# A change to a kernel

A Trainium2 kernel in raw Bass for eight cores. Each change is traced through the code before it is run; then its result is given, and at the end why.

## The inputs

From the reference program:

~~~python
D_MODEL = 1024
BATCH = 4
SEQ = 4096
DEPTH = 1
CHUNK = 64
N_META = 16
Q_BLOCK = 128
D_CONV = 512
CONV_WIDTH = 31
N_HEADS = 8
QK_NOPE = 64
QK_ROPE = 32
V_HEAD = 64
D_ATTN = N_HEADS * V_HEAD
Q_LORA = 384
KV_LORA = 256
ROPE_THETA = 10000.0
D_MIX = D_CONV + D_ATTN
D_IN = 2 * D_CONV + Q_LORA + KV_LORA + QK_ROPE
D_FF = 2816
FFN_CONV_WIDTH = 3
EPS = 1e-6
NEG = -1e30
def setup_inputs(seed: int = 0) -> dict:
    key = jax.random.key(seed)
    ks = jax.random.split(key, 24)
    f32 = jnp.float32
    def nrm(k, shape, scale):
        return jax.random.normal(k, shape, f32) * scale
    def gain(k, shape):
        return 1.0 + 0.02 * jax.random.normal(k, shape, f32)
    L = DEPTH
    return {
        'x': jax.random.normal(ks[0], (BATCH, SEQ, D_MODEL), f32),
        'meta_tokens': nrm(ks[1], (N_META, D_MODEL), 1.0),
        'mix_norm_g': gain(ks[2], (L, D_MODEL)),
        'w_in': nrm(ks[3], (L, D_MODEL, D_IN), D_MODEL ** -0.5),
        'q_norm_g': gain(ks[4], (L, Q_LORA)),
        'w_uq': nrm(ks[5], (L, Q_LORA, N_HEADS * (QK_NOPE + QK_ROPE)), Q_LORA ** -0.5),
        'kv_norm_g': gain(ks[6], (L, KV_LORA)),
        'w_ukv': nrm(ks[7], (L, KV_LORA, N_HEADS * (QK_NOPE + V_HEAD)), KV_LORA ** -0.5),
        'conv_w': nrm(ks[8], (L, CONV_WIDTH, D_CONV), CONV_WIDTH ** -0.5),
        'conv_b': nrm(ks[9], (L, D_CONV), 0.02),
        'conv_ln_g': gain(ks[10], (L, D_CONV)),
        'conv_ln_b': nrm(ks[11], (L, D_CONV), 0.02),
        'conv_out_g': gain(ks[12], (L, D_CONV)),
        'attn_out_g': gain(ks[13], (L, D_ATTN)),
        'w_out': nrm(ks[14], (L, D_MIX, D_MODEL), D_MIX ** -0.5),
        'ffn_norm_g': gain(ks[15], (L, D_MODEL)),
        'w_ffn_up': nrm(ks[16], (L, D_MODEL, 2 * D_FF), D_MODEL ** -0.5),
        'ffn_conv_w': nrm(ks[17], (L, FFN_CONV_WIDTH, 2 * D_FF), FFN_CONV_WIDTH ** -0.5),
        'ffn_conv_b': nrm(ks[18], (L, 2 * D_FF), 0.02),
        'w_ffn_down': nrm(ks[19], (L, D_FF, D_MODEL), D_FF ** -0.5),
        'final_norm_g': gain(ks[20], (D_MODEL,)),
    }
~~~

## The kernel

This version passes the check below. Parts that the changes do not touch are left out, as marked.

~~~python
import numpy as np
import ml_dtypes
from contextlib import ExitStack
import concourse.bass as bass
import concourse.mybir as mybir
from concourse.bass_utils import run_bass_kernel_spmd
F32 = mybir.dt.float32
BF = mybir.dt.bfloat16
AF = mybir.ActivationFunctionType
ALU = mybir.AluOpType
D = 1024
NWIN = 2080
HALO = 32
# ... lines 14 to 19 stand in the diff
SCALE = 96 ** -0.5
NEGM = -30000.0
UPAD = 30
V_GOUT = 0
V_CW = 8
V_CB = V_CW + 124
V_LG = V_CB + 4
V_LB = V_LG + 4
# ... lines 28 to 34 stand in the diff
        self.lo = lo
        self.hi = hi
        self.n = 0
# ... lines 38 to 43 left out
    def up(self, name, shape, dt=F32):
        sz = self._size(shape, dt)
        off = self.lo
        self.lo += sz
        assert self.lo <= self.hi, ("SBUF overflow", name, self.lo, self.hi)
        self.n += 1
        return self.nc.alloc_sbuf_tensor_at("%s_%d" % (name, self.n), list(shape), dt, offset=off)
# ... lines 51 to 56 left out
def blocks_of(n, bs=128):
    return [(r, min(bs, n - r)) for r in range(0, n, bs)]
def build():
    nc = bass.Bass("TRN2", target_bir_lowering=False)
    es = ExitStack()
    def dram(name, shape, dt=F32, out=False):
        return nc.dram_tensor(name, list(shape), dt, kind="ExternalOutput" if out else "ExternalInput")
    xw_d = dram("xw", [NWIN, D])
# ... lines 65 to 70 left out
    maskq_d = dram("maskq", [9, NWIN], BF)
    ident_d = dram("ident", [128, 128], BF)
    vecs_d = dram("vecs", [128, NV])
    gin_d = dram("gin", [128, D])
    gq_d = dram("gq", [128, 384])
    gkv_d = dram("gkv", [128, 256])
    gffn_d = dram("gffn", [128, D])
    gfin_d = dram("gfin", [128, D])
    win_d = dram("win", [128, 8, 1696])
    wuq_d = dram("wuq", [128, 3, 768])
    wk_d = dram("wk", [128, 2, 512])
    wv_d = dram("wv", [128, 2, 512])
    wout_d = dram("wout", [128, 8, D])
# ... lines 84 to 101 stand in the diff
    ckvnT = A.up("ckvnT", [128, 2, NK], BF)
    krotT = A.up("krotT", [32, NK], BF)
    cqnT = A.up("cqnT", [128, 3, NWIN], BF)
# ... lines 105 to 107 left out
    mark_lat = A.lo
    diag = A.up("diag", [128, 4, 31, 128], BF)
    uT = A.up("uT", [128, 4, UPAD + NWIN], BF)
    mark1 = A.lo
    win = A.up("win", [128, 8, 1696], BF)
    gin = A.up("gin", [128, D])
# ... lines 114 to 118 left out
    junk = A.up("junk", [128, D], BF)
    junku = A.up("junku", [128, 384], BF)
    nbs = [A.up("nb%d" % i, [128, D], BF) for i in range(2)]
# ... lines 122 to 127 left out
    A.lo = mark1
    y_sb = A.up("y_sb", [128, 4, 512])
    ybf = A.up("ybf", [128, 4, 512], BF)
    ysq = A.up("ysq", [128, 4, 512], BF)
# ... lines 132 to 137 stand in the diff
    Vt = A.up("Vt", [128, 33, 8, 65], BF)
    KTs = [A.up("KT%d" % i, [128, NK], BF) for i in range(2)]
# ... lines 140 to 142 left out
    qbf = [A.up("qbf%d" % i, [128, 768], BF) for i in range(2)]
    csq3 = A.up("csq3", [128, 17, 128])
# ... lines 145 to 164 stand in the diff
    for g in range(4):
        for bi, (r0, nb) in enumerate(blocks_of(512)):
            B1.append((xp_d, g * 512 + r0, nb, r0, g, g * 512 + r0, None, g * 4 + bi, None))
    B1.append((meta_d, 0, NMETA, 0, 4, NPRE, None, 16, None))
    B1.append((xw_d, 0, HALO, 0, 5, None, 0, None, 0))
    for g in range(4):
        for bi, (r0, nb) in enumerate(blocks_of(512)):
            B1.append((xw_d, HALO + g * 512 + r0, nb, r0, 6 + g, KOWN + g * 512 + r0, HALO + g * 512 + r0,
# ... lines 173 to 191 left out
    GL = []
# ... lines 193 to 259 left out
        for (c0, n) in key_tiles:
# ... lines 261 to 285 left out
    for u, un in enumerate(U3):
# ... lines 287 to 293 left out
        if un[0] != "E":
            slot[u] = len(slot_user)
            slot_user.append(u)
# ... lines 297 to 302 left out
    s_ocp = sem("o_copied")
    s_orc = sem("o_reciprocal")
# ... lines 305 to 356 stand in the diff
        e.dma_start(gin[:], gin_d.ap()).then_inc(s_gains, 16)
        e.dma_start(gq[:], gq_d.ap()).then_inc(s_gains, 16)
# ... lines 359 to 361 left out
        for b, (src, row, nb, r0, g, kcol, wcol, ck, cq) in enumerate(B1):
            if b >= 3:
                e.wait_ge(s_nb, b - 2)
            e.dma_start(xts[b % 3][:nb], src.ap()[row:row + nb, :]).then_inc(s_x[b % 3], 16)
# ... lines 366 to 373 left out
        for n in range(16):
            if n >= 2:
                e.wait_ge(s_wout, n - 1)
            kc, hf = n // 2, n % 2
            e.dma_start(wstage[n % 2][:], wout_d.ap()[:, kc, hf * 512:(hf + 1) * 512]).then_inc(s_wst[n % 2], 16)
        for (s, v) in END3:
# ... lines 380 to 401 stand in the diff
            e.dma_start(wuq[:, kc, :], wuq_d.ap()[:, kc, :], max_dma_last_dim=8192).then_inc(s_w3, 16)
        for kc in range(2):
            e.dma_start(wk[:, kc, :], wk_d.ap()[:, kc, :], max_dma_last_dim=8192).then_inc(s_w3, 16)
            e.dma_start(wv[:, kc, :], wv_d.ap()[:, kc, :], max_dma_last_dim=8192).then_inc(s_w3, 16)
        for (s, v) in END1 + END2:
            e.wait_ge(s, v)
        e.memset(rden[:], 0.0).then_inc(s_mem3, 1)
# ... lines 409 to 429 stand in the diff
        for t in range(STEPS1):
            b = t - 7
            if 0 <= b < NB1:
                nb = B1[b][2]
                for n in units_of(b):
                    _, kind, k = U1[n]
# ... lines 436 to 439 left out
                    if kind == "kv":
                        e.transpose(psb[:, tb, 0:nb], latkv[k % 2][:nb, 0:128], ident[:nb, :nb])
                        e.transpose(psb[:, tb, 128:128 + nb], latkv[k % 2][:nb, 128:256], ident[:nb, :nb])
                        e.transpose(psb[0:32, tb, 256:256 + nb], krot_sb[k % 2][:nb, 0:32], ident[:nb, :nb]).then_inc(s_pltr, 1)
                    else:
                        e.transpose(psb[:, tb, 0:nb], latq[k % 2][:nb, 0:128], ident[:nb, :nb])
                        e.transpose(psb[:, tb, 128:128 + nb], latq[k % 2][:nb, 128:256], ident[:nb, :nb])
                        e.transpose(psb[:, tb, 256:256 + nb], latq[k % 2][:nb, 256:384], ident[:nb, :nb]).then_inc(s_pltr, 1)
            if t in glu_at:
                m = glu_at[t]
                g, i, wcol, ntok, _ = GL[m]
# ... lines 451 to 456 left out
                for kc in range(8):
                    mm = e.matmul(ps[:, 7, 0:ntok], win[:, kc, 512 + i * 128:512 + (i + 1) * 128], nT[:, kc, 0:ntok], start=(kc == 0), stop=(kc == 7))
                mm.then_inc(s_pglu, 1)
            b = t - 5
            if 0 <= b < NB1:
                nb, r0, g = B1[b][2], B1[b][3], B1[b][4]
# ... lines 463 to 488 left out
        for ti, (c0, n) in enumerate(C2):
# ... lines 490 to 510 left out
        for bi, (c0, nk) in enumerate(key_blocks):
# ... lines 512 to 540 left out
    def pe_stage3b(e):
# ... lines 542 to 545 left out
        for t in range(len(U3) + 11):
# ... lines 547 to 555 left out
            if u in gidx:
                _, h, qc, nq, grp, first, last = U3[u]
# ... lines 558 to 563 left out
                for i, (kc0, nk, K, bi, qo) in enumerate(grp):
                    mm = e.matmul(ps[0:65, 6, qo:nq], Vt[:nk, bi, h, :], PTs[g % 2][:nk, i, qo:nq],
                                  start=(first and i == 0), stop=(last and i == len(grp) - 1))
                mm.then_inc(s_pv, 1)
            u = t
            if u in slot:
                r = slot[u]
                b0 = 2 * (r % 3)
# ... lines 572 to 577 left out
                if u in kidx:
                    _, h, c0, n = U3[u]
                    for kc in range(2):
                        mm = e.matmul(ps[0:64, b0, 0:n], wk[:, kc, h * 64:(h + 1) * 64], ckvnT[:, kc, c0:c0 + n], start=(kc == 0), stop=(kc == 1))
                    mm.then_inc(s_pk, 1)
                else:
                    _, h, qc, nq, grp, first, last = U3[u]
                    if first:
                        e.wait_ge(s_kcp, 9 * (h + 1))
# ... lines 587 to 669 stand in the diff
            b = t - 8
            if 0 <= b < NB1:
                nb, kcol, wcol = B1[b][2], B1[b][5], B1[b][6]
                for n in units_of(b):
                    tb = 2 + n % 2
                    e.wait_ge(s_pltr, n + 1)
                    if U1[n][1] == "kv":
                        src = psb[:, tb, 0:256].rearrange("p (k t) -> p k t", k=2)[:, :, 0:nb]
                        e.activation(ckvnT[:, :, kcol:kcol + nb], src, AF.Copy)
                        e.activation(krotT[0:32, kcol:kcol + nb], psb[0:32, tb, 256:256 + nb], AF.Copy).then_inc(s_latT, 1)
                    else:
                        src = psb[:, tb, 0:384].rearrange("p (k t) -> p k t", k=3)[:, :, 0:nb]
                        e.activation(cqnT[:, :, wcol:wcol + nb], src, AF.Copy).then_inc(s_latT, 1)
# ... lines 683 to 690 left out
            if 0 <= b < NB1:
                nb = B1[b][2]
                for n in units_of(b):
                    w = 256 if U1[n][1] == "kv" else 384
                    e.wait_ge(s_plat, n + 1)
                    e.activation(junku[:nb, 0:w], ps[:nb, 4 + n % 2, 0:w], AF.Square, accum_out=statu[:nb, 3 * n + 0:3 * n + 1]).then_inc(s_usq, 1)
                    e.wait_ge(s_usq, n + 1)
                    e.activation(statu[:nb, 3 * n + 1:3 * n + 2], statu[:nb, 3 * n + 0:3 * n + 1], AF.Sqrt, bias=EPS, scale=1.0 / w).then_inc(s_urt, 1)
            b = t - 4
            if 0 <= b < NB1:
                nb, r0, g = B1[b][2], B1[b][3], B1[b][4]
# ... lines 702 to 718 left out
    def act_stage2(e):
# ... lines 720 to 722 left out
        for ti, (c0, n) in enumerate(C2):
# ... lines 724 to 739 left out
            for i in range(4):
                k = ti * 4 + i
                e.wait_ge(s_t2, k + 1)
                e.activation(swT[:, i, c0:c0 + n], tmp2[k % 2][:, 0:n], AF.Silu, bias=vecs[:, V_LB + i:V_LB + i + 1],
                             scale=vecs[:, V_LG + i:V_LG + i + 1]).then_inc(s_sw, 1)
    def act_stage3a(e):
# ... lines 746 to 748 left out
        for bi, (c0, nk) in enumerate(key_blocks):
            e.wait_ge(s_pv0, bi + 1)
            src = ps[:nk, 6 + bi % 2, :].rearrange("p (h d) -> p h d", h=8)
            e.activation(Vt[:nk, bi, :, 0:64], src, AF.Copy).then_inc(s_v, 1)
        for t in range(17 + 3):
            bi = t - 3
            if bi >= 0:
                c0, nb = win_blocks[bi]
                e.wait_ge(s_pqt, bi + 1)
                src = psb[0:96, 4 + bi % 2, :].rearrange("p (h t) -> p h t", h=8)[:, :, 0:nb]
                e.activation(QT[0:96, :, c0:c0 + nb], src, AF.Copy).then_inc(s_qt, 1)
            bi = t - 1
            if 0 <= bi < 17:
                c0, nb = win_blocks[bi]
                for half in range(2):
                    e.wait_ge(s_pq, 2 * bi + half + 1)
                    if bi >= 2:
                        e.wait_ge(s_pqt, bi - 1)
                    src = ps[:nb, 2 * (bi % 2) + half, 0:384].rearrange("p (h d) -> p h d", h=4)
                    dst = qbf[bi % 2][:nb, half * 384:(half + 1) * 384].rearrange("p (h d) -> p h d", h=4)
                    e.activation(dst[:, :, 0:64], src[:, :, 0:64], AF.Copy).then_inc(s_qn, 1)
    def act_stage3b(e):
        for u, un in enumerate(U3):
            if un[0] != "G":
                continue
            _, h, qc, nq, grp, first, last = un
            g = gidx[u]
            gs, nk, qo = len(grp), grp[0][1], grp[0][4]
            b0 = 2 * (slot[u] % 3)
            e.wait_ge(s_qk, g + 1)
# ... lines 779 to 852 stand in the diff
        e.wait_ge(s_ident, 16)
        glu_at = {gl[4] + 1: m for m, gl in enumerate(GL)}
        for t in range(STEPS1):
            if t in glu_at:
                m = glu_at[t]
                g, i, wcol, ntok, _ = GL[m]
                e.wait_ge(s_sig, m + 1)
                e.tensor_tensor(uT[:, i, UPAD + wcol:UPAD + wcol + ntok], ps[:, 6, 0:ntok], sig_sb[m % 2][:, 0:ntok], ALU.mult).then_inc(s_glu, 1)
            b = t - 6
            if 0 <= b < NB1:
                nb, ck, cq = B1[b][2], B1[b][7], B1[b][8]
                for n in units_of(b):
                    _, kind, k = U1[n]
                    bank = 4 + n % 2
                    e.wait_ge(s_urt, n + 1)
                    e.reciprocal(statu[:nb, 3 * n + 2:3 * n + 3], statu[:nb, 3 * n + 1:3 * n + 2]).then_inc(s_urc, 1)
                    e.wait_ge(s_urc, n + 1)
                    if kind == "kv":
# ... lines 871 to 877 left out
                        e.tensor_tensor(rtmp[:nb, 0, :], x1, cos, ALU.mult).then_inc(s_rope, 1)
                        e.tensor_tensor(rtmp[:nb, 1, :], x2, sin, ALU.mult).then_inc(s_rope, 1)
                        e.wait_ge(s_rope, 6 * k + 2)
                        e.tensor_tensor(kr[:nb, 0:16], rtmp[:nb, 0, :], rtmp[:nb, 1, :], ALU.subtract).then_inc(s_rope, 1)
                        e.tensor_tensor(rtmp[:nb, 2, :], x2, cos, ALU.mult).then_inc(s_rope, 1)
                        e.tensor_tensor(rtmp[:nb, 3, :], x1, sin, ALU.mult).then_inc(s_rope, 1)
                        e.wait_ge(s_rope, 6 * k + 5)
                        e.tensor_tensor(kr[:nb, 16:32], rtmp[:nb, 2, :], rtmp[:nb, 3, :], ALU.add).then_inc(s_rope, 1)
# ... lines 886 to 909 left out
        for ti, (c0, n) in enumerate(C2):
# ... lines 911 to 933 left out
    def dve_stage3a(e):
# ... lines 935 to 941 left out
        for bi in range(17):
            c0, nb = win_blocks[bi]
            for half in range(2):
# ... lines 945 to 960 left out
                e.tensor_tensor(dst[:, :, 80:96], t[2], t[3], ALU.add).then_inc(s_qr, 1)
    def dve_stage3b(e):
        for t in range(len(U3) + 11):
            u = t - 10
            if u in eidx:
                _, h, qc, nq = U3[u]
# ... lines 967 to 969 left out
                e.tensor_tensor(oT[po:po + 64, h // 2, qc:qc + nq], osbs[n % 2][0:64, 0:nq], ps[0:64, 7, 0:nq], ALU.mult).then_inc(s_omul, 1)
            u = t - 5
            if u in eidx:
                _, h, qc, nq = U3[u]
# ... lines 974 to 979 left out
                e.reciprocal(rden[64:65, 0:nq], osbs[n % 2][64:65, 0:nq]).then_inc(s_orc, 1)
            u = t - 4
            if u in eidx:
                _, h, qc, nq = U3[u]
                n = eidx[u]
                e.wait_ge(s_pv, sum(1 for x in gidx if x < u))
# ... lines 986 to 989 left out
            if u in kidx:
                _, h, c0, n = U3[u]
                e.wait_ge(s_pk, kidx[u] + 1)
# ... lines 993 to 1083 stand in the diff
        block.tensor(pe_program)
        block.scalar(act_program)
        block.vector(dve_program)
# ... lines 1087 to 1090 left out
def _prep_shared(inp):
# ... lines 1092 to 1094 left out
    sh["ident"] = np.eye(128, dtype=np.float32).astype(ml_dtypes.bfloat16)
    vecs = np.zeros((128, NV), np.float32)
# ... lines 1097 to 1119 left out
    wup = f(inp["w_ffn_up"])[0].reshape(8, 128, 2, 22, 128)
# ... lines 1121 to 1191 left out
~~~

## The check

Each version is built for the chip and then run in the instruction-level simulator with its race detector on. The run must end, and the outputs must be finite and agree with the reference within bounds. A version can fail by a data race, a semaphore race, a deadlock, NaN or inf, wrong values, a read of memory that it has not written, or a refusal by the build. The simulator fills memory that was never written with NaN and refuses most reads of bytes that still belong to an earlier tile.

## Change 1, to the kernel above

~~~diff
--- before.py
+++ after.py
@@ -14,6 +14,8 @@
 NOWN = 2048
 NPRE = 2048
 NMETA = 16
+SEG = 512
+SEGW = SEG + 2
 NK = NPRE + NMETA + NOWN
 KOWN = NPRE + NMETA
 EPS = 1e-6
@@ -28,7 +30,6 @@
 V_FW = V_LB + 4
 V_FB = V_FW + 132
 NV = V_FB + 44
-FFN_MACROS = [[(32, 510), (542, 173)], [(715, 510), (1225, 173)], [(1398, 510), (1908, 172)]]
 class Arena:
     def __init__(self, nc, lo=16512, hi=229344):
         self.nc = nc
@@ -84,18 +85,21 @@
     wup_d = dram("wup", [22, 128, 8, 256])
     wdn_d = dram("wdn", [128, 22, D])
     out_d = dram("out", [NOWN, D], out=True)
+    h1_d = nc.dram_tensor("h1_spill", [NOWN, D], F32, kind="Internal")
     A = Arena(nc)
     ident = A.up("ident", [128, 128], BF)
     onesm = A.up("onesm", [128, 128], BF)
     onecol = A.up("onecol", [128, 1], BF)
     onesf = A.up("onesf", [128, 64], F32)
     vecs = A.up("vecs", [128, NV])
-    swT = A.up("swT", [128, 4, NWIN], BF)
     stat1 = A.up("stat1", [128, 34 * 3])
     statu = A.up("statu", [128, 50 * 3])
     statc = A.up("statc", [128, 18 * 6])
     statf = A.up("statf", [128, 18 * 3])
     statd = A.up("statd", [128, 18 * 3])
+    mhalf = A.up("mhalf", [128, 4])
+    mark_swT = A.lo
+    swT = A.up("swT", [128, 4, NWIN], BF)
     ps = es.enter_context(nc.psum_tensor("ps", [128, 8, 512], F32))
     psb = ps.bitcast(BF)
     mark_persist = A.lo
@@ -132,6 +136,7 @@
     stat = A.up("stat", [128, 3, 512])
     tmp2 = [A.up("tmp2_%d" % i, [128, 512]) for i in range(2)]
     A.lo = mark_lat
+    top_hi = A.hi
     wout = A.down("wout", [128, 8, D], BF)
     oT = A.down("oT", [128, 4, NWIN], BF)
     QT = A.up("QT", [128, 8, NWIN], BF)
@@ -145,20 +150,29 @@
     rt3 = A.up("rt3", [128, 4, 4, 16])
     wstage = [A.up("wst%d" % i, [128, 512]) for i in range(2)]
     A.lo = mark_persist
+    A.hi = top_hi
     gfin = A.up("gfin", [128, D])
+    nT2 = A.up("nT2", [128, 8, 4, SEGW], BF)
+    wups = [A.up("wup%d" % i, [128, 8, 256], BF) for i in range(4)]
+    mark_act = A.lo
+    actT = A.up("actT", [128, 22, 4, SEG], BF)
+    wdn = A.up("wdn", [128, 22, D], BF)
+    A.lo = mark_act
     gffn = A.up("gffn", [128, D])
-    wdn = A.up("wdn", [128, 22, D], BF)
-    h1 = A.up("h1", [128, 6, D])
-    nT2 = A.up("nT2", [128, 8, 688], BF)
-    actT = A.up("actT", [128, 22, 688], BF)
-    wups = [A.up("wup%d" % i, [128, 8, 256], BF) for i in range(2)]
-    xt5 = [A.up("xt5_%d" % i, [128, D]) for i in range(2)]
+    xt5 = [A.up("xt5_%d" % i, [128, D]) for i in range(3)]
+    h1s = [A.up("h1_%d" % i, [128, D]) for i in range(3)]
     sqs = [A.up("sq5_%d" % i, [128, 4, 128], BF) for i in range(2)]
     junk5 = A.up("junk5", [128, D], BF)
-    n2t = A.up("n2", [128, D], BF)
-    accs = [A.up("acc%d" % i, [128, 512]) for i in range(4)]
-    sgs = [A.up("sg%d" % i, [128, 512]) for i in range(2)]
-    outs = A.up("outs", [128, D])
+    n2s = [A.up("n2_%d" % i, [128, D], BF) for i in range(2)]
+    A.lo = mark_swT
+    accs = [[A.up("acc%d_%d" % (i, z), [128, SEG]) for z in range(2)] for i in range(3)]
+    sgs = [A.up("sg%d" % i, [128, SEG]) for i in range(2)]
+    A.lo = nT2_lo = mark_persist + 4096
+    h1r = [A.up("h1r%d" % i, [128, D]) for i in range(3)]
+    outs = [A.up("outs%d" % i, [128, D]) for i in range(2)]
+    junk6 = A.up("junk6", [128, D], BF)
+    exa = [A.up("exa%d" % z, [128, 22, 4, 2]) for z in range(2)]
+    ext = A.up("ext", [128, 22, 4, 2])
     def sem(name):
         return es.enter_context(nc.semaphore(name))
     B1 = []
@@ -305,52 +319,44 @@
     s_obc = sem("o_broadcast")
     s_omul = sem("o_scaled")
     END3 = [(s_omul, NE), (s_pv, NG), (s_exp, NG), (s_kcp, 72), (s_wout, 16), (s_qt, 17), (s_v, 33)]
-    BL, UP, DN = [], [], []
-    for mi, macro in enumerate(FFN_MACROS):
-        o = 0
-        hs = 0
-        bl, offs = [], []
-        for si, (s, n) in enumerate(macro):
-            offs.append(o)
-            for (r0, nb) in blocks_of(n + 2):
-                bl.append((mi, s, s - 2 + r0, nb, o + r0, hs))
-                hs += 1
-            o += n + 2
-        BL.append(bl)
-        UP.append([(j, si, offs[si], n) for j in range(22) for si, (s, n) in enumerate(macro)])
-    NBL = [len(bl) for bl in BL]
-    blo = [sum(NBL[:i]) for i in range(4)]
+    F1B = [(HALO - 2, 2)] + [(HALO + b * 128, 128) for b in range(16)]
+    NF1 = len(F1B)
+    NSP = [5, 6, 5]
+    UPU = [(j, k) for j in range(22) for k in range(4)]
     s_gains5 = sem("gains5_loaded")
-    s_actz = sem("actT_zeroed")
+    s_mhalf = sem("minus_half_set")
     s_sq5 = sem("mix_squared")
     s_pst = sem("mix_sums")
-    s_cst = sem("mix_sums_copied")
-    s_crt = sem("mix_root")
+    s_cst = sem("mix_means")
     s_crc = sem("mix_rstd")
-    s_x5 = [sem("x5_loaded%d" % i) for i in range(2)]
+    s_x5 = [sem("x5_loaded%d" % i) for i in range(3)]
     s_pmix = sem("mix_product")
     s_h = sem("h_steps")
     s_hsq = sem("h_squared")
-    s_hrt = sem("h_root")
+    s_hms = sem("h_mean")
     s_hrc = sem("h_rstd")
     s_n2 = sem("h_normed")
     s_pn2 = sem("n2_transposed")
     s_nT2 = sem("nT2_copied")
-    s_wup = [sem("wup_loaded%d" % i) for i in range(2)]
+    s_spill = [sem("h_spilled%d" % i) for i in range(3)]
+    s_wup = [sem("wup_loaded%d" % i) for i in range(4)]
     s_wdn = sem("wdn_loaded")
     s_pup = sem("up_product")
+    s_pux = sem("up_tail_product")
     s_acc = sem("up_biased")
     s_tap = sem("up_taps")
     s_sg = sem("up_silu")
     s_act = sem("up_gated")
+    s_ext = sem("up_tail_steps")
+    s_exs = sem("up_tail_silu")
+    s_h1r = [sem("h_reloaded%d" % i) for i in range(3)]
     s_pdn = sem("down_product")
     s_dadd = sem("down_added")
     s_dsq = sem("down_squared")
-    s_drt = sem("down_root")
+    s_dms = sem("down_mean")
     s_drc = sem("down_rstd")
     s_dout = sem("down_out")
-    s_out = sem("out_stored")
-    NOUT = blo[3]
+    s_out = [sem("out_stored%d" % i) for i in range(2)]
     def sp_program(e):
         e.dma_start(ident[:], ident_d.ap()).then_inc(s_ident, 16)
         e.dma_start(vecs[:], vecs_d.ap()).then_inc(s_vecs, 16)
@@ -380,22 +386,36 @@
             e.wait_ge(s, v)
         e.dma_start(gfin[:], gfin_d.ap()).then_inc(s_gains5, 16)
         e.dma_start(gffn[:], gffn_d.ap()).then_inc(s_gains5, 16)
-        for mi in range(3):
-            for k, (_, s, tok0, nb, col, hs) in enumerate(BL[mi]):
-                n = blo[mi] + k
-                if n >= 2:
-                    e.wait_ge(s_h, 4 * (n - 1))
-                e.dma_start(xt5[n % 2][:nb], xw_d.ap()[tok0:tok0 + nb, :]).then_inc(s_x5[n % 2], 16)
-            for k, (_, s, tok0, nb, col, hs) in enumerate(BL[mi]):
-                n = blo[mi] + k
-                lo = max(tok0, s)
+        for t in range(NF1 + 2):
+            if t < NF1:
+                tok0, nb = F1B[t]
+                if t >= 3:
+                    e.wait_ge(s_h, 4 * (t - 2))
+                e.dma_start(xt5[t % 3][:nb], xw_d.ap()[tok0:tok0 + nb, :]).then_inc(s_x5[t % 3], 16)
+            n = t - 2
+            if n >= 1:
+                e.wait_ge(s_h, 4 * (n + 1))
+                e.dma_start(h1_d.ap()[(n - 1) * 128:n * 128, :], h1s[n % 3][:]).then_inc(s_spill[n % 3], 16)
+        e.wait_ge(s_pup, 88)
+        e.wait_ge(s_pux, 22)
+        for i in range(3):
+            e.wait_ge(s_spill[i], 16 * NSP[i])
+        for t in range(16 + 2):
+            if t < 16:
+                if t >= 3:
+                    e.wait_ge(s_dout, t - 2)
+                e.dma_start(h1r[t % 3][:], h1_d.ap()[t * 128:(t + 1) * 128, :]).then_inc(s_h1r[t % 3], 16)
+            n = t - 2
+            if n >= 0:
                 e.wait_ge(s_dout, n + 1)
-                e.dma_start(out_d.ap()[lo - HALO:tok0 + nb - HALO, :], outs[lo - tok0:nb, :]).then_inc(s_out, 16)
-        e.wait_ge(s_out, 16 * NOUT)
+                e.dma_start(out_d.ap()[n * 128:(n + 1) * 128, :], outs[n % 2][:]).then_inc(s_out[n % 2], 16)
+        for i in range(2):
+            e.wait_ge(s_out[i], 16 * 8)
     def pool_program(e):
         e.memset(onesm[:], 1.0 / 512.0).then_inc(s_mem, 1)
         e.memset(onecol[:], 1.0).then_inc(s_mem, 1)
         e.memset(onesf[:], 1.0).then_inc(s_mem, 1)
+        e.memset(mhalf[:], -0.5).then_inc(s_mhalf, 1)
         for kc in range(8):
             e.dma_start(win[:, kc, :], win_d.ap()[:, kc, :], max_dma_last_dim=8192).then_inc(s_win, 16)
         for kc in range(3):
@@ -409,21 +429,36 @@
         e.memset(Vt[:, :, :, 64:65], 1.0).then_inc(s_mem3, 1)
         for (s, v) in END3:
             e.wait_ge(s, v)
-        e.memset(actT[:], 0.0).then_inc(s_actz, 1)
-        for mi in range(3):
-            for k, (_, s, tok0, nb, col, hs) in enumerate(BL[mi]):
-                n = blo[mi] + k
-                if n >= 1:
-                    e.wait_ge(s_pst, 2 * n)
+        for j in range(4):
+            e.dma_start(wups[j][:], wup_d.ap()[j], max_dma_last_dim=8192).then_inc(s_wup[j], 16)
+        for t in range(NF1 + 4):
+            if t < NF1:
+                tok0, nb = F1B[t]
+                if t >= 1:
+                    e.wait_ge(s_pst, 2 * t)
                 e.tensor_tensor(sqs[0][:, :, 0:nb], swT[:, :, tok0:tok0 + nb], swT[:, :, tok0:tok0 + nb], ALU.mult).then_inc(s_sq5, 1)
                 e.tensor_tensor(sqs[1][:, :, 0:nb], oT[:, :, tok0:tok0 + nb], oT[:, :, tok0:tok0 + nb], ALU.mult).then_inc(s_sq5, 1)
-            for j in range(22):
-                w = mi * 22 + j
-                if w >= 2:
-                    e.wait_ge(s_pup, 2 * (w - 1))
-                e.dma_start(wups[w % 2][:], wup_d.ap()[j], max_dma_last_dim=8192).then_inc(s_wup[w % 2], 16)
-                if mi == 0:
-                    e.dma_start(wdn[:, j, :], wdn_d.ap()[:, j, :], max_dma_last_dim=8192).then_inc(s_wdn, 16)
+            n = t - 1
+            if 0 <= n < NF1:
+                nb = F1B[n][1]
+                e.wait_ge(s_cst, n + 1)
+                e.tensor_tensor(statc[:nb, 6 * n + 2:6 * n + 4], statc[:nb, 6 * n:6 * n + 2], mhalf[:nb, 0:2], ALU.pow).then_inc(s_crc, 1)
+            n = t - 3
+            if 0 <= n < NF1:
+                nb = F1B[n][1]
+                e.wait_ge(s_hms, n + 1)
+                e.tensor_tensor(statf[:nb, 3 * n + 2:3 * n + 3], statf[:nb, 3 * n + 1:3 * n + 2], mhalf[:nb, 0:1], ALU.pow).then_inc(s_hrc, 1)
+        for j in range(22):
+            if j >= 4:
+                e.wait_ge(s_pup, 4 * (j - 3))
+                e.wait_ge(s_pux, j - 3)
+                e.dma_start(wups[j % 4][:], wup_d.ap()[j], max_dma_last_dim=8192).then_inc(s_wup[j % 4], 16)
+            if j == 0:
+                e.wait_ge(s_pmix, NF1)
+            e.dma_start(wdn[:, j, :], wdn_d.ap()[:, j, :], max_dma_last_dim=8192).then_inc(s_wdn, 16)
+        for n in range(16):
+            e.wait_ge(s_dms, n + 1)
+            e.tensor_tensor(statd[:, 3 * n + 2:3 * n + 3], statd[:, 3 * n + 1:3 * n + 2], mhalf[:, 0:1], ALU.pow).then_inc(s_drc, 1)
     def pe_stage1(e):
         e.wait_ge(s_ident, 16)
         glu_at = {gl[4]: m for m, gl in enumerate(GL)}
@@ -587,83 +622,83 @@
                     for i, (kc0, nk, K, bi, qo) in enumerate(grp):
                         mm = e.matmul(ps[:nk, b0 + i, qo:nq], KTs[h % 2][0:K, kc0:kc0 + nk], QT[0:K, h, qc + qo:qc + nq], start=True, stop=True)
                     mm.then_inc(s_qk, 1)
-    def pe_stage5(e, mi):
-        bl = BL[mi]
-        n0 = blo[mi]
-        if mi == 0:
-            for (s, v) in END3:
-                e.wait_ge(s, v)
-        else:
-            e.wait_ge(s_tap, mi * 44 * 4)
-            e.wait_ge(s_dadd, 2 * n0)
-        for t in range(len(bl) + 6):
-            k = t - 6
-            if 0 <= k < len(bl):
-                n = n0 + k
-                nb = bl[k][3]
-                e.wait_ge(s_n2, n + 1)
-                if k >= 2:
-                    e.wait_ge(s_nT2, n - 1)
-                for kc in range(8):
-                    mm = e.transpose(psb[:, 4 + k % 2, kc * 128:kc * 128 + nb], n2t[:nb, kc * 128:(kc + 1) * 128], ident[:nb, :nb])
-                mm.then_inc(s_pn2, 1)
-            k = t - 3
-            if 0 <= k < len(bl):
-                n = n0 + k
-                _, s, tok0, nb, col, hs = bl[k]
-                if k >= 1:
-                    e.wait_ge(s_h, 4 * n)
-                for half in range(2):
-                    for i in range(4):
-                        e.matmul(ps[:nb, half, :], swT[:, i, tok0:tok0 + nb], wout[:, i, half * 512:(half + 1) * 512], start=(i == 0), stop=(i == 3))
-                    for i in range(4):
-                        mm = e.matmul(ps[:nb, 2 + half, :], oT[:, i, tok0:tok0 + nb], wout[:, 4 + i, half * 512:(half + 1) * 512], start=(i == 0), stop=(i == 3))
-                mm.then_inc(s_pmix, 1)
-            k = t - 1
-            if 0 <= k < len(bl):
-                n = n0 + k
-                nb = bl[k][3]
+    def pe_mix(e):
+        for (s, v) in END3:
+            e.wait_ge(s, v)
+        for t in range(NF1 + 4):
+            n = t - 1
+            if 0 <= n < NF1:
+                nb = F1B[n][1]
                 for z in range(2):
                     e.wait_ge(s_sq5, 2 * n + z + 1)
-                    if k >= 1:
-                        e.wait_ge(s_cst, 2 * (n - 1) + z + 1)
+                    if n >= 1:
+                        e.wait_ge(s_cst, n)
                     for i in range(4):
-                        mm = e.matmul(ps[:nb, 6 + z, 0:1], sqs[z][:, i, 0:nb], onecol[:, 0:1], start=(i == 0), stop=(i == 3))
+                        mm = e.matmul(ps[:nb, 7, z:z + 1], sqs[z][:, i, 0:nb], onecol[:, 0:1], start=(i == 0), stop=(i == 3))
                     mm.then_inc(s_pst, 1)
-        e.wait_ge(s_nT2, n0 + len(bl))
-        for k, (j, si, c0, n) in enumerate(UP[mi]):
-            uq = mi * 44 + k
-            w = mi * 22 + j
-            if si == 0:
-                e.wait_ge(s_wup[w % 2], 16 * (w // 2 + 1))
-            if k >= 3:
-                e.wait_ge(s_tap, 4 * (uq - 2))
-            b0 = 2 * (k % 3)
+            n = t - 2
+            if 0 <= n < NF1:
+                tok0, nb = F1B[n]
+                for half in range(2):
+                    u = 2 * n + half
+                    b0 = 2 * (u % 3)
+                    if u >= 3:
+                        e.wait_ge(s_h, 2 * (u - 2))
+                    for i in range(4):
+                        e.matmul(ps[:nb, b0, :], swT[:, i, tok0:tok0 + nb], wout[:, i, half * 512:(half + 1) * 512], start=(i == 0), stop=(i == 3))
+                    for i in range(4):
+                        mm = e.matmul(ps[:nb, b0 + 1, :], oT[:, i, tok0:tok0 + nb], wout[:, 4 + i, half * 512:(half + 1) * 512], start=(i == 0), stop=(i == 3))
+                    mm.then_inc(s_pmix, 1)
+            n = t - 4
+            if 0 <= n < NF1:
+                nb = F1B[n][1]
+                e.wait_ge(s_n2, n + 1)
+                if n >= 1:
+                    e.wait_ge(s_nT2, n)
+                for kc in range(8):
+                    mm = e.transpose(psb[:, 6, kc * 128:kc * 128 + nb], n2s[n % 2][:nb, kc * 128:(kc + 1) * 128], ident[:nb, :nb])
+                mm.then_inc(s_pn2, 1)
+    def pe_up(e):
+        e.wait_ge(s_nT2, NF1)
+        e.wait_ge(s_h, 4 * NF1)
+        for m, (j, k) in enumerate(UPU):
+            if k == 0:
+                e.wait_ge(s_wup[j % 4], 16 * (j // 4 + 1))
+            if m >= 3:
+                e.wait_ge(s_tap, 4 * (m - 2))
+            b0 = 2 * (m % 3)
             for z in range(2):
                 for kc in range(8):
-                    mm = e.matmul(ps[:, b0 + z, 0:n + 2], wups[w % 2][:, kc, z * 128:(z + 1) * 128], nT2[:, kc, c0:c0 + n + 2], start=(kc == 0), stop=(kc == 7))
+                    mm = e.matmul(ps[:, b0 + z, :], wups[j % 4][:, kc, z * 128:(z + 1) * 128], nT2[:, kc, k, 0:SEG], start=(kc == 0), stop=(kc == 7))
             mm.then_inc(s_pup, 1)
-        e.wait_ge(s_act, (mi + 1) * 44)
-        if mi == 0:
-            e.wait_ge(s_wdn, 16 * 22)
-        for k, (_, s, tok0, nb, col, hs) in enumerate(bl):
-            n = n0 + k
-            if k == 0:
-                e.wait_ge(s_tap, (mi + 1) * 44 * 4)
-            if k >= 2:
-                e.wait_ge(s_dadd, 2 * (n - 1))
-            b0 = 4 + 2 * (k % 2)
+            if k == 3:
+                for z in range(2):
+                    for kc in range(8):
+                        mm = e.matmul(ps[:, 6 + z, j * 16:(j + 1) * 16], wups[j % 4][:, kc, z * 128:(z + 1) * 128], nT2[:, kc, :, SEG - 2:SEG + 2],
+                                      start=(j == 0 and kc == 0), stop=(kc == 7), skip_group_check=True)
+                mm.then_inc(s_pux, 1)
+    def pe_down(e):
+        e.wait_ge(s_act, 88)
+        e.wait_ge(s_ext, 13)
+        e.wait_ge(s_wdn, 16 * 22)
+        e.wait_ge(s_tap, 4 * 88)
+        for n in range(16):
+            b0 = 2 * (n % 4)
+            if n >= 4:
+                e.wait_ge(s_dadd, 2 * (n - 3))
+            k, r = n // 4, (n % 4) * 128
             for half in range(2):
                 for j in range(22):
-                    mm = e.matmul(ps[:nb, b0 + half, :], actT[:, j, col:col + nb], wdn[:, j, half * 512:(half + 1) * 512], start=(j == 0), stop=(j == 21))
+                    mm = e.matmul(ps[:, b0 + half, :], actT[:, j, k, r:r + 128], wdn[:, j, half * 512:(half + 1) * 512], start=(j == 0), stop=(j == 21))
             mm.then_inc(s_pdn, 1)
     def pe_program(e):
         pe_stage1(e)
         pe_stage2(e)
         pe_stage3a(e)
         pe_stage3b(e)
-        for mi in range(3):
-            pe_stage5(e, mi)
+        pe_mix(e)
+        pe_up(e)
+        pe_down(e)
     def act_stage1(e):
         glu_at = {gl[4] + 1: m for m, gl in enumerate(GL)}
         for t in range(STEPS1):
@@ -779,74 +814,64 @@
             if g >= 2:
                 e.wait_ge(s_pv, g - 1)
             e.activation(PTs[g % 2][:nk, 0:gs, qo:nq], ps[:nk, b0:b0 + gs, qo:nq], AF.Exp, scale=SCALE).then_inc(s_exp, 1)
-    def act_stage5(e, mi):
-        bl = BL[mi]
-        n0 = blo[mi]
-        if mi == 0:
-            for (s, v) in END3:
-                e.wait_ge(s, v)
-        for t in range(len(bl) + 7):
-            k = t - 7
-            if 0 <= k < len(bl):
-                n = n0 + k
-                nb, col = bl[k][3], bl[k][4]
+    def act_mix(e):
+        for (s, v) in END3:
+            e.wait_ge(s, v)
+        for t in range(NF1 + 4):
+            n = t - 4
+            if 0 <= n < NF1:
+                nb = F1B[n][1]
                 e.wait_ge(s_pn2, n + 1)
-                if mi >= 1:
-                    e.wait_ge(s_pup, mi * 44)
-                src = psb[:, 4 + k % 2, :].rearrange("p (k t) -> p k t", k=8)[:, :, 0:nb]
-                e.activation(nT2[:, :, col:col + nb], src, AF.Copy).then_inc(s_nT2, 1)
-            k = t - 5
-            if 0 <= k < len(bl):
-                n = n0 + k
-                nb, hs = bl[k][3], bl[k][5]
+                src = psb[:, 6, :].rearrange("p (k t) -> p k t", k=8)
+                if n == 0:
+                    e.activation(nT2[:, :, 0, 0:2], src[:, :, 0:2], AF.Copy).then_inc(s_nT2, 1)
+                else:
+                    k, r = (n - 1) // 4, ((n - 1) % 4) * 128
+                    if r == 384 and k < 3:
+                        e.activation(nT2[:, :, k + 1, 0:2], src[:, :, 126:128], AF.Copy)
+                    e.activation(nT2[:, :, k, 2 + r:2 + r + 128], src[:, :, 0:128], AF.Copy).then_inc(s_nT2, 1)
+            n = t - 2
+            if 0 <= n < NF1:
+                nb = F1B[n][1]
                 e.wait_ge(s_h, 4 * n + 4)
-                e.activation(junk5[:nb], h1[:nb, hs, :], AF.Square, accum_out=statf[:nb, 3 * n + 0:3 * n + 1]).then_inc(s_hsq, 1)
+                e.activation(junk5[:nb], h1s[n % 3][:nb], AF.Square, accum_out=statf[:nb, 3 * n:3 * n + 1]).then_inc(s_hsq, 1)
                 e.wait_ge(s_hsq, n + 1)
-                e.activation(statf[:nb, 3 * n + 1:3 * n + 2], statf[:nb, 3 * n + 0:3 * n + 1], AF.Sqrt, bias=EPS, scale=1.0 / D).then_inc(s_hrt, 1)
-            k = t - 2
-            if 0 <= k < len(bl):
-                n = n0 + k
-                nb = bl[k][3]
-                for z in range(2):
-                    e.wait_ge(s_pst, 2 * n + z + 1)
-                    e.activation(statc[:nb, 6 * n + 3 * z:6 * n + 3 * z + 1], ps[:nb, 6 + z, 0:1], AF.Copy).then_inc(s_cst, 1)
-                    e.wait_ge(s_cst, 2 * n + z + 1)
-                    e.activation(statc[:nb, 6 * n + 3 * z + 1:6 * n + 3 * z + 2], statc[:nb, 6 * n + 3 * z:6 * n + 3 * z + 1], AF.Sqrt, bias=EPS, scale=1.0 / 512).then_inc(s_crt, 1)
-        NU = len(UP[mi])
-        for t in range(NU + 2):
-            k = t - 2
-            if 0 <= k < NU:
-                uq = mi * 44 + k
-                j, si, c0, n = UP[mi][k]
-                e.wait_ge(s_tap, 4 * uq + 4)
-                if uq >= 2:
-                    e.wait_ge(s_act, uq - 1)
-                e.activation(sgs[uq % 2][:, 0:n], accs[2 * (uq % 2)][:, 0:n], AF.Silu).then_inc(s_sg, 1)
-            k = t
-            if k < NU:
-                uq = mi * 44 + k
-                j, si, c0, n = UP[mi][k]
-                e.wait_ge(s_pup, uq + 1)
-                if uq >= 2:
-                    e.wait_ge(s_act, uq - 1)
+                e.activation(statf[:nb, 3 * n + 1:3 * n + 2], statf[:nb, 3 * n:3 * n + 1], AF.Identity, bias=EPS, scale=1.0 / D).then_inc(s_hms, 1)
+    def act_up(e):
+        e.wait_ge(s_pmix, 2 * NF1)
+        for t in range(88 + 3):
+            m = t - 1
+            if 0 <= m < 88:
+                j, k = UPU[m]
+                e.wait_ge(s_pup, m + 1)
+                if m >= 3:
+                    e.wait_ge(s_act, m - 2)
                 for z in range(2):
                     cc = j + 22 * z
-                    e.activation(accs[2 * (uq % 2) + z][:, 0:n], ps[:, 2 * (k % 3) + z, 2:n + 2], AF.Identity,
+                    e.activation(accs[m % 3][z][:], ps[:, 2 * (m % 3) + z, :], AF.Identity,
                                  bias=vecs[:, V_FB + cc:V_FB + cc + 1], scale=vecs[:, V_FW + cc * 3 + 2:V_FW + cc * 3 + 3]).then_inc(s_acc, 1)
-        for k in range(len(bl)):
-            n = n0 + k
-            nb, hs = bl[k][3], bl[k][5]
+            m = t - 2
+            if 0 <= m < 88:
+                e.wait_ge(s_tap, 4 * m + 2)
+                if m >= 2:
+                    e.wait_ge(s_act, m - 1)
+                e.activation(sgs[m % 2][:, 0:SEG - 2], accs[m % 3][0][:, 2:SEG], AF.Silu).then_inc(s_sg, 1)
+        e.wait_ge(s_ext, 12)
+        e.activation(ext[:], exa[0][:], AF.Silu).then_inc(s_exs, 1)
+    def act_down(e):
+        for n in range(16):
             e.wait_ge(s_dadd, 2 * n + 2)
-            e.activation(junk5[:nb], h1[:nb, hs, :], AF.Square, accum_out=statd[:nb, 3 * n + 0:3 * n + 1]).then_inc(s_dsq, 1)
+            e.activation(junk6[:], h1r[n % 3][:], AF.Square, accum_out=statd[:, 3 * n:3 * n + 1]).then_inc(s_dsq, 1)
             e.wait_ge(s_dsq, n + 1)
-            e.activation(statd[:nb, 3 * n + 1:3 * n + 2], statd[:nb, 3 * n + 0:3 * n + 1], AF.Sqrt, bias=EPS, scale=1.0 / D).then_inc(s_drt, 1)
+            e.activation(statd[:, 3 * n + 1:3 * n + 2], statd[:, 3 * n:3 * n + 1], AF.Identity, bias=EPS, scale=1.0 / D).then_inc(s_dms, 1)
     def act_program(e):
         act_stage1(e)
         act_stage2(e)
         act_stage3a(e)
         act_stage3b(e)
-        for mi in range(3):
-            act_stage5(e, mi)
+        act_mix(e)
+        act_up(e)
+        act_down(e)
     def dve_stage1(e):
         e.memset(uT[:, :, 0:UPAD], 0.0).then_inc(s_upad, 1)
         e.wait_ge(s_vecs, 16)
@@ -993,91 +1018,109 @@
                 if h >= 2:
                     e.wait_ge(s_qk, last_group_of_head[h - 2] + 1)
                 e.tensor_copy(KTs[h % 2][0:64, c0:c0 + n], ps[0:64, 2 * (slot[u] % 3), 0:n]).then_inc(s_kcp, 1)
-    def dve_stage5(e, mi):
-        bl = BL[mi]
-        n0 = blo[mi]
-        if mi == 0:
-            for (s, v) in END3:
-                e.wait_ge(s, v)
-            e.wait_ge(s_gains5, 32)
-            e.wait_ge(s_actz, 1)
-        for t in range(len(bl) + 6):
-            k = t - 5
-            if 0 <= k < len(bl):
-                n = n0 + k
-                nb, hs = bl[k][3], bl[k][5]
-                e.wait_ge(s_hrt, n + 1)
-                e.reciprocal(statf[:nb, 3 * n + 2:3 * n + 3], statf[:nb, 3 * n + 1:3 * n + 2]).then_inc(s_hrc, 1)
+    def dve_mix(e):
+        for (s, v) in END3:
+            e.wait_ge(s, v)
+        e.wait_ge(s_gains5, 32)
+        e.wait_ge(s_mhalf, 1)
+        for t in range(NF1 + 4):
+            n = t - 1
+            if 0 <= n < NF1:
+                nb = F1B[n][1]
+                e.wait_ge(s_pst, 2 * n + 2)
+                e.tensor_scalar(statc[:nb, 6 * n:6 * n + 2], ps[:nb, 7, 0:2], 1.0 / 512, EPS, ALU.mult, ALU.add).then_inc(s_cst, 1)
+            n = t - 2
+            if 0 <= n < NF1:
+                nb = F1B[n][1]
+                e.wait_ge(s_crc, n + 1)
+                e.wait_ge(s_x5[n % 3], 16 * (n // 3 + 1))
+                if n >= 4:
+                    e.wait_ge(s_spill[n % 3], 16 * ((n - 3 + 2) // 3 if n % 3 == 0 else (n - 3) // 3 + 1))
+                for half in range(2):
+                    u = 2 * n + half
+                    b0 = 2 * (u % 3)
+                    hv = h1s[n % 3][:nb, half * 512:(half + 1) * 512]
+                    e.wait_ge(s_pmix, u + 1)
+                    e.scalar_tensor_tensor(hv, ps[:nb, b0, :], statc[:nb, 6 * n + 2:6 * n + 3], xt5[n % 3][:nb, half * 512:(half + 1) * 512], ALU.mult, ALU.add).then_inc(s_h, 1)
+                    e.wait_ge(s_h, 2 * u + 1)
+                    e.scalar_tensor_tensor(hv, ps[:nb, b0 + 1, :], statc[:nb, 6 * n + 3:6 * n + 4], hv, ALU.mult, ALU.add).then_inc(s_h, 1)
+            n = t - 3
+            if 0 <= n < NF1:
+                nb = F1B[n][1]
                 e.wait_ge(s_hrc, n + 1)
-                if n >= 1:
-                    e.wait_ge(s_pn2, n)
-                e.scalar_tensor_tensor(n2t[:nb], h1[:nb, hs, :], statf[:nb, 3 * n + 2:3 * n + 3], gffn[:nb], ALU.mult, ALU.mult).then_inc(s_n2, 1)
-            k = t - 4
-            if 0 <= k < len(bl):
-                n = n0 + k
-                nb, hs = bl[k][3], bl[k][5]
-                for z in range(2):
-                    e.wait_ge(s_crt, 2 * n + z + 1)
-                    e.reciprocal(statc[:nb, 6 * n + 3 * z + 2:6 * n + 3 * z + 3], statc[:nb, 6 * n + 3 * z + 1:6 * n + 3 * z + 2]).then_inc(s_crc, 1)
-                e.wait_ge(s_crc, 2 * n + 2)
-                e.wait_ge(s_pmix, n + 1)
-                e.wait_ge(s_x5[n % 2], 16 * (n // 2 + 1))
-                if mi >= 1:
-                    e.wait_ge(s_dout, blo[mi - 1] + min(hs + 1, NBL[mi - 1]))
-                for half in range(2):
-                    hv = h1[:nb, hs, half * 512:(half + 1) * 512]
-                    e.scalar_tensor_tensor(hv, ps[:nb, half, :], statc[:nb, 6 * n + 2:6 * n + 3], xt5[n % 2][:nb, half * 512:(half + 1) * 512], ALU.mult, ALU.add).then_inc(s_h, 1)
-                    e.wait_ge(s_h, 4 * n + 2 * half + 1)
-                    e.scalar_tensor_tensor(hv, ps[:nb, 2 + half, :], statc[:nb, 6 * n + 5:6 * n + 6], hv, ALU.mult, ALU.add).then_inc(s_h, 1)
-        NU = len(UP[mi])
-        for t in range(NU + 2):
-            k = t - 2
-            if 0 <= k < NU:
-                uq = mi * 44 + k
-                j, si, c0, n = UP[mi][k]
-                e.wait_ge(s_sg, uq + 1)
-                if mi >= 1 and k == 0:
-                    e.wait_ge(s_pdn, n0)
-                e.tensor_tensor(actT[:, j, c0 + 2:c0 + 2 + n], sgs[uq % 2][:, 0:n], accs[2 * (uq % 2) + 1][:, 0:n], ALU.mult).then_inc(s_act, 1)
-            k = t - 1
-            if 0 <= k < NU:
-                uq = mi * 44 + k
-                j, si, c0, n = UP[mi][k]
+                if n >= 2:
+                    e.wait_ge(s_pn2, n - 1)
+                e.scalar_tensor_tensor(n2s[n % 2][:nb], h1s[n % 3][:nb], statf[:nb, 3 * n + 2:3 * n + 3], gffn[:nb], ALU.mult, ALU.mult).then_inc(s_n2, 1)
+    def dve_up(e):
+        for t in range(88 + 3):
+            m = t - 1
+            if 0 <= m < 88:
+                j, k = UPU[m]
                 for z in range(2):
                     cc = j + 22 * z
-                    ac = accs[2 * (uq % 2) + z][:, 0:n]
-                    bank = 2 * (k % 3) + z
-                    e.wait_ge(s_acc, 2 * uq + 2)
-                    e.scalar_tensor_tensor(ac, ps[:, bank, 1:n + 1], vecs[:, V_FW + cc * 3 + 1:V_FW + cc * 3 + 2], ac, ALU.mult, ALU.add).then_inc(s_tap, 1)
-                    e.wait_ge(s_tap, 4 * uq + 2 * z + 1)
-                    e.scalar_tensor_tensor(ac, ps[:, bank, 0:n], vecs[:, V_FW + cc * 3:V_FW + cc * 3 + 1], ac, ALU.mult, ALU.add).then_inc(s_tap, 1)
-        for t in range(len(bl) + 1):
-            k = t - 1
-            if k >= 0:
-                n = n0 + k
-                nb, hs = bl[k][3], bl[k][5]
-                e.wait_ge(s_drt, n + 1)
-                e.reciprocal(statd[:nb, 3 * n + 2:3 * n + 3], statd[:nb, 3 * n + 1:3 * n + 2]).then_inc(s_drc, 1)
+                    ac = accs[m % 3][z][:, 2:SEG]
+                    bank = 2 * (m % 3) + z
+                    e.wait_ge(s_acc, 2 * m + z + 1)
+                    e.scalar_tensor_tensor(ac, ps[:, bank, 1:SEG - 1], vecs[:, V_FW + cc * 3 + 1:V_FW + cc * 3 + 2], ac, ALU.mult, ALU.add).then_inc(s_tap, 1)
+                    e.wait_ge(s_tap, 4 * m + 2 * z + 1)
+                    e.scalar_tensor_tensor(ac, ps[:, bank, 0:SEG - 2], vecs[:, V_FW + cc * 3:V_FW + cc * 3 + 1], ac, ALU.mult, ALU.add).then_inc(s_tap, 1)
+            m = t - 2
+            if 0 <= m < 88:
+                j, k = UPU[m]
+                e.wait_ge(s_sg, m + 1)
+                e.wait_ge(s_tap, 4 * m + 4)
+                if m == 0:
+                    for i in range(3):
+                        e.wait_ge(s_spill[i], 16 * NSP[i])
+                    e.wait_ge(s_pn2, NF1)
+                    e.wait_ge(s_hsq, NF1)
+                    e.wait_ge(s_pst, 2 * NF1)
+                e.tensor_tensor(actT[:, j, k, 0:SEG - 2], sgs[m % 2][:, 0:SEG - 2], accs[m % 3][1][:, 2:SEG], ALU.mult).then_inc(s_act, 1)
+        e.wait_ge(s_pux, 22)
+        for z in range(2):
+            x = ps[:, 6 + z, 0:352].rearrange("p (j k c) -> p j k c", j=22, k=4)
+            ck = 6 * z
+            for tap in (2, 1, 0):
+                wv_ = vecs[:, V_FW + 66 * z:V_FW + 66 * (z + 1)].rearrange("p (j w) -> p j w", w=3)[:, :, tap:tap + 1]
+                wb = wv_.unsqueeze(3).broadcast_to([128, 22, 4, 2])
+                if tap == 2:
+                    e.tensor_tensor(exa[z][:], x[:, :, :, 2:4], wb, ALU.mult).then_inc(s_ext, 1)
+                else:
+                    if tap == 0:
+                        e.wait_ge(s_ext, ck + 3)
+                    e.tensor_tensor(ext[:], x[:, :, :, tap:tap + 2], wb, ALU.mult).then_inc(s_ext, 1)
+                    e.wait_ge(s_ext, ck + (2 if tap == 1 else 4))
+                    e.tensor_tensor(exa[z][:], exa[z][:], ext[:], ALU.add).then_inc(s_ext, 1)
+            e.wait_ge(s_ext, ck + 5)
+            fb = vecs[:, V_FB + 22 * z:V_FB + 22 * (z + 1)].unsqueeze(2).unsqueeze(3).broadcast_to([128, 22, 4, 2])
+            e.tensor_tensor(exa[z][:], exa[z][:], fb, ALU.add).then_inc(s_ext, 1)
+        e.wait_ge(s_ext, 12)
+        e.wait_ge(s_exs, 1)
+        e.tensor_tensor(actT[:, :, :, SEG - 2:SEG], ext[:], exa[1][:], ALU.mult).then_inc(s_ext, 1)
+    def dve_down(e):
+        for t in range(16 + 1):
+            n = t
+            if n < 16:
+                b0 = 2 * (n % 4)
+                e.wait_ge(s_pdn, n + 1)
+                e.wait_ge(s_h1r[n % 3], 16 * (n // 3 + 1))
+                for half in range(2):
+                    hv = h1r[n % 3][:, half * 512:(half + 1) * 512]
+                    e.tensor_tensor(hv, ps[:, b0 + half, :], hv, ALU.add).then_inc(s_dadd, 1)
+            n = t - 1
+            if n >= 0:
                 e.wait_ge(s_drc, n + 1)
-                if n >= 1:
-                    e.wait_ge(s_out, 16 * n)
-                e.scalar_tensor_tensor(outs[:nb], h1[:nb, hs, :], statd[:nb, 3 * n + 2:3 * n + 3], gfin[:nb], ALU.mult, ALU.mult).then_inc(s_dout, 1)
-            k = t
-            if k < len(bl):
-                n = n0 + k
-                nb, hs = bl[k][3], bl[k][5]
-                b0 = 4 + 2 * (k % 2)
-                e.wait_ge(s_pdn, n + 1)
-                for half in range(2):
-                    hv = h1[:nb, hs, half * 512:(half + 1) * 512]
-                    e.tensor_tensor(hv, ps[:nb, b0 + half, :], hv, ALU.add).then_inc(s_dadd, 1)
+                if n >= 2:
+                    e.wait_ge(s_out[n % 2], 16 * (n // 2))
+                e.scalar_tensor_tensor(outs[n % 2][:], h1r[n % 3][:], statd[:, 3 * n + 2:3 * n + 3], gfin[:], ALU.mult, ALU.mult).then_inc(s_dout, 1)
     def dve_program(e):
         dve_stage1(e)
         dve_stage2(e)
         dve_stage3a(e)
         dve_stage3b(e)
-        for mi in range(3):
-            dve_stage5(e, mi)
+        dve_mix(e)
+        dve_up(e)
+        dve_down(e)
     with nc.Block() as block:
         block.sync(sp_program)
         block.gpsimd(pool_program)
~~~

### Trace

1. Hunks, in order.
 - Constants: `SEG`=512, `SEGW`=514; `FFN_MACROS` goes.
 - DRAM and persistent SBUF: `h1_spill`, `mhalf`; `swT` moves after the statistics.
 - `top_hi`, then `A.hi = top_hi`: a new layout for the last stages, with `accs`/`sgs` over `swT` and `h1r`/`outs`/`junk6`/`exa`/`ext` over `nT2`.
 - Semaphores: per-slot `s_x5`, `s_spill`, `s_wup`, `s_h1r`, `s_out`; `s_mhalf`, `s_pux`, `s_ext`, `s_exs`, means in place of roots.
 - SP: x loads, h1 spills, reloads, stores. Pool: squares, `pow`, weight loads.
 - PE: `pe_mix` (banks 0-5 products, 6 transposes, 7 sums), `pe_up` (0-5, tails in 6-7), `pe_down` (all 8).
 - ACT and DVE: matching mix, up and down.

2. Space. With 32-byte rounding, the tiles below `swT` come to 256+256+32+256+1280+416+608+448+224+224+32 = 4032, so `mark_swT` = 20544. `swT` is 16640, so `mark_persist` = 37184. `gfin` ends at 41280, `nT2` (32896) at 74176, `wups` (16384) at 90560, `actT` (90112) at 180672, `wdn` (45056) at 225728. The limit is 229344, leaving 3616 if no `down` precedes `top_hi`; lines 122-127 are left out. `accs` and `sgs` need 16384 of `swT`'s 16640. The `h1r` group is 12288+8192+2048+1408+704 = 24640, within `nT2`'s 32896. It fits.

3. Overlap with live data. `wout` is 212960-229344, `oT` 196320-212960. The temporaries `gffn`…`n2s` end at 127424, below `oT`. Only `wdn` touches `oT` and `wout`. Its guard is `e.wait_ge(s_pmix, NF1)`, i.e. 17, but `pe_mix` increments once per half, 34 in all. Can `wdn` land while `wout` is still read? The Pool loop just before runs to t=20 and waits `s_hms` 17. ACT raises that for n=16 after `s_h` 68, and DVE raises 67 and 68 after `s_pmix` 34. The short count is covered by the `s_hms` wait.

4. `actT` over the temporaries. DVE's first `actT` write (m=0) waits all spills, `s_pn2` 17, `s_hsq` 17, `s_pst` 34. That covers DMA reads of `h1s`, PE reads of `n2s` and `sqs`, and ACT's `junk5`. `xt5` and `gffn` are read by DVE itself, and `s_pn2` 17 implies `s_n2` 17. Closed.

5. `accs` over `swT`: ACT waits `s_pmix` 34. PE has then read `swT`, and Pool's squares came earlier through `s_sq5`. Closed.

6. Is `mhalf` ordered for Pool? Pool writes it and never waits `s_mhalf`. The Trainium skill's GPSIMD page says consecutive Pool instructions are no barrier. Pool's first `pow` waits `s_cst` 1, and DVE raised that after `e.wait_ge(s_mhalf, 1)`. Ordered through DVE.

7. Mix loop. t=0: Pool squares block 0 (2 rows). t=1: Pool waits `s_pst` 2; PE sums block 0 in bank 7 columns 0 and 1; DVE raises `s_cst` 1; Pool `pow`. t=2: PE u=0,1 in banks 0-1, 2-3; DVE adds `xt5[0]`, reaching `s_h` 4. The second sum's `start` clears bank 7's bits, not data, and the first sum is finished. u=3 waits `s_h` 2, which is u=0's last read of banks 0-1. Middle trip t=9: PE mixes n=7, DVE n=7 needs `s_crc` 8 from Pool's t=8, Pool's `hrc` n=6 needs ACT's t=8, PE transposes n=5 after DVE's t=8. Last trip t=20: n=16 is transposed and copied. No dependency points to a later trip.

8. Spill slots. Blocks 1..16 give slot 0: 3,6,9,12,15; slot 1: 1,4,…,16; slot 2: 2,5,…,14, so `NSP` [5,6,5] is right. n=6 waits (3+2)//3 = 1; n=4 waits 1; n=16 waits 13//3+1 = 5, block 13 being slot 1's fifth. n=3 overwrites the never-spilled block 0; ACT's read of it precedes DVE's own `n2` of block 0 through `s_hrc`, at DVE trip 3 against trip 5. Load t waits `s_h` 4(t-2). No shared in-flight counts.

9. `nT2`. n=0 fills k=0 columns 0:2; n=4,8,12 also fill the next k's 0:2; all 514 columns are written for each k. The extra copy carries no increment, but the following ACT instruction does, and the Trainium skill's PSUM page gives ScalarE a strict FIFO queue.

10. Up loop. m=3 waits `s_tap` 4, freeing banks 0-1. ACT m=3 waits `s_act` 1, freeing `accs[0]`. DVE's tap z waits `s_acc` 2m+z+1, so ACT may still read bank b0+1 while DVE reads b0: different banks. `Silu` waits 4m+2, the end of z=0; the gate waits 4m+4. m=87 ends at `s_tap` 352, `s_act` 88. Output p takes columns p, p+1, p+2; `accs[2:512]` with ps 1:511 and 0:510 gives p=0..509. Pool's load of j=4 waits `s_pup` 4 and `s_pux` 1, both reads of slot 0. Closed.

11. Tails. Only j=0, kc=0 has `start`. Does j=1 add onto stale data? That start clears bank 6 (then 7) for all four quadrants. j=1's kc=0 finds columns 16:32 clear and overwrites; kc≥1 accumulates. No other group uses banks 6-7 meanwhile, and columns are disjoint. Bank 6's last ACT read is covered by `s_nT2` 17, bank 7's by `s_h` 68. By the skill's bit rule the values are right, and all of 0:352 is written.

12. The tail's moving operand is [128,4,4] against an output of [128,16]: equal counts of 16. Whether the builder objects to differing ranks is not shown.

13. `s_ext`. Per z: tap 2 →1, tap 1 →2 and 3, tap 0 →4 and 5, bias →6, then 12 and final 13. Each in-place step waits the previous count, and z=1's first `ext` write comes after the wait for 5. Tap windows x[2:4], x[1:3], x[0:2] give p=510, 511. Weight index 66z+3j+tap agrees with cc*3. The operands have three free dimensions and one PSUM input each. `exa` over `nT2`: `s_pux` 22 follows every product in PE order.

14. Down. SP waits `s_pup` 88, `s_pux` 22 and all spills before reloading over `nT2`. PE n=3 uses banks 6-7 after `s_ext` 13; n=4 waits `s_dadd` 2. Load 3 waits `s_dout` 1; `outs` n=2 waits 16 on slot 0. Last: n=15 waits `s_out[1]` 112, seven stores; the final wait is 128 each. SP's trip t needs only DVE trips up to t-2 before its load, so no cycle arises.

15. `pow` on GPSIMD uses SBUF operands only, so the PSUM ban is kept. Whether that ALU operation is accepted there, the Trainium skill does not say. (mean+eps)^-0.5 is the reciprocal root wanted.

16. Weighing. No ordering or value fault was found. The riskiest new access is `wdn` over `wout`/`oT` behind a wait of half the needed count; Pool's `s_hms` 17 wait closes it. What remains is build acceptance: the `pow` on Pool and the matmul's rank mismatch. The forecast is a pass.

Verdict before the run: it passes the check (chance of passing: 77 in 100).

### Result

The version passed the check. It also gave the right result on a Trainium2 chip.

## Why change 1 passed

A near version failed with a semaphore race:

~~~text
SemaphoreRace: DVE (I-16899) waits for semaphore $204 out_stored >= 224, which can be met by SP (I-409) (incremented it to 224) and also by SP (I-411) (incremented it to 240): on hardware the wait may pass after either.
~~~

From that version to this one (the hunks that bear on the fault; 5 others are left out):

~~~diff
--- before.py
+++ after.py
@@ -356,5 +357,5 @@
     s_drc = sem("down_rstd")
     s_dout = sem("down_out")
-    s_out = sem("out_stored")
+    s_out = [sem("out_stored%d" % i) for i in range(2)]
     def sp_program(e):
         e.dma_start(ident[:], ident_d.ap()).then_inc(s_ident, 16)
@@ -407,6 +409,7 @@
             if n >= 0:
                 e.wait_ge(s_dout, n + 1)
-                e.dma_start(out_d.ap()[n * 128:(n + 1) * 128, :], outs[n % 2][:]).then_inc(s_out, 16)
-        e.wait_ge(s_out, 16 * 16)
+                e.dma_start(out_d.ap()[n * 128:(n + 1) * 128, :], outs[n % 2][:]).then_inc(s_out[n % 2], 16)
+        for i in range(2):
+            e.wait_ge(s_out[i], 16 * 8)
     def pool_program(e):
         e.memset(onesm[:], 1.0 / 512.0).then_inc(s_mem, 1)
@@ -1108,5 +1112,5 @@
                 e.wait_ge(s_drc, n + 1)
                 if n >= 2:
-                    e.wait_ge(s_out, 16 * (n - 1))
+                    e.wait_ge(s_out[n % 2], 16 * (n // 2))
                 e.scalar_tensor_tensor(outs[n % 2][:], h1r[n % 3][:], statd[:, 3 * n + 2:3 * n + 3], gfin[:], ALU.mult, ALU.mult).then_inc(s_dout, 1)
     def dve_program(e):
~~~

The place most easily broken is the reuse of the two `outs` tiles while their stores are in flight. The near version counted all sixteen stores on one `s_out`. Its DVE wait `e.wait_ge(s_out, 16 * (n - 1))` asks for 224 at n=15, meant as the fourteenth store, n=13, which reads `outs[1]`.

DVE has already raised `s_dout` to 15 by then, so SP may issue store 14 as well. The message names that pair: SP I-409 takes the count to 224 and I-411 to 240. By the arithmetic these are likely stores 13 and 14.

The deciding rule is in the message, and the DMA page agrees: a DMA's 16 increments come from engines that finish independently, so two DMAs in flight on one semaphore can meet a wait before the earlier has ended.

The passing lines increment `s_out[n % 2]` and wait `e.wait_ge(s_out[n % 2], 16 * (n // 2))`. At n=15 that is 112 on slot 1, exactly stores 1, 3, 5, 7, 9, 11 and 13. The next increment of that slot is store 15, which needs `s_dout` 16, raised by the very instruction behind the wait. Store 14 counts on slot 0.

Whether the near version corrupts output on a chip: not run.

The trace in hindsight. The forecast was right. Step 11 as worded gives bank 7's last read to ACT, but it is DVE's `tensor_scalar` that reads it, and `s_h` 68 does follow that read. Steps 8 and 14 decided it: the slot counts 5, 6, 5 and the waits of 16 and 112 recount correctly. Step 14 gave the `s_out` totals but left out why no other increment can reach slot 1 during the wait: store 15 needs `s_dout` 16.

The ranked risk, `wdn` behind `s_pmix` 17 where 34 are raised, is soundly closed by Pool's `s_hms` 17 wait.

The result settles steps 12 and 15: the builder takes the [128,4,4] moving operand against 16 output columns, and `pow` on Pool gives right values, on the chip too. Step 2 depended on left-out lines 122-127; the build fitted.

To carry over. When DMA stores rotate through several tiles and a wait guards the reuse of one tile, check whether a later store can be in flight on the same semaphore; with one semaphore per tile, confirm that the next store of that tile cannot be issued until the wait has passed or the stores it counts have completed.
